# A change to a kernel

A Trainium2 kernel in Tile. Each change is traced through the code before it is run; then its result is given, and at the end why.

## The inputs

From the reference program:

~~~python
D_MODEL = 1024
BATCH = 1
SEQ = 512
DEPTH = 2
GRID_W = 64
CTX_LEN = 256
HEAD_DIM = 64
NORM_EPS = 1e-6
POOL_WIDTH = D_MODEL // 4
POOL_WINDOWS = (2, 4, 8, 16)
POOL_GROUP = POOL_WIDTH // 4
GLA_WIDTH = D_MODEL // 4
GLA_DK = 64
GLA_DV = 64
GLA_HEADS = GLA_WIDTH // GLA_DV
GLA_GATE_RANK = 16
GLA_GATE_NORM = 16.0
GLA_CHUNK = 64
ATTN_WIDTH = D_MODEL // 2
ATTN_Q_HEADS = ATTN_WIDTH // HEAD_DIM
ATTN_KV_HEADS = ATTN_Q_HEADS // 4
ATTN_KV_WIDTH = ATTN_KV_HEADS * HEAD_DIM
Q_BLOCK = 128
ROPE_THETA = 10000.0
MLP_HIDDEN = 4 * D_MODEL
IN_SIZES = (POOL_WIDTH,
            GLA_HEADS * GLA_DK, GLA_HEADS * GLA_DK,
            GLA_WIDTH, GLA_WIDTH,
            GLA_GATE_RANK, GLA_GATE_RANK,
            ATTN_WIDTH, ATTN_KV_WIDTH, ATTN_KV_WIDTH)
IN_WIDTH = sum(IN_SIZES)
MIX_WIDTH = POOL_WIDTH + GLA_WIDTH + ATTN_WIDTH
kernel_name = "hybrid_pool_gla_gqa_prefix_dit"
_drawn_inputs = setup_inputs
def setup_inputs(seed: int = 0) -> dict:
    key = jax.random.key(seed)
    ks = jax.random.split(key, 20)
    D = D_MODEL
    nrm = lambda k, shape, scale: jax.random.normal(k, shape, jnp.float32) * scale
    return {
        "x": nrm(ks[0], (BATCH, SEQ, D), 1.0),
        "c": nrm(ks[1], (BATCH, D), 1.0),
        "ctx": nrm(ks[2], (BATCH, CTX_LEN, D), 1.0),
        "c_ctx": nrm(ks[3], (D,), 1.0),
        "w_mod": nrm(ks[4], (DEPTH, D, 6 * D), 0.5 * D ** -0.5),
        "b_mod": nrm(ks[5], (DEPTH, 6 * D), 0.01),
        "g_mix": 1.0 + nrm(ks[6], (DEPTH, D), 0.05),
        "w_in": nrm(ks[7], (DEPTH, D, IN_WIDTH), D ** -0.5),
        "w_pool": nrm(ks[8], (DEPTH, 4, POOL_GROUP, POOL_GROUP), POOL_GROUP ** -0.5),
        "s_pool": 1.0 + nrm(ks[9], (DEPTH, POOL_WIDTH), 0.1),
        "w_gate": nrm(ks[10], (DEPTH, 2, GLA_GATE_RANK, GLA_HEADS * GLA_DK), GLA_GATE_RANK ** -0.5),
        "b_gate": nrm(ks[11], (DEPTH, 2, GLA_HEADS * GLA_DK), 0.1),
        "g_gla": 1.0 + nrm(ks[12], (DEPTH, GLA_DV), 0.05),
        "g_q": 1.0 + nrm(ks[13], (DEPTH, HEAD_DIM), 0.05),
        "g_k": 1.0 + nrm(ks[14], (DEPTH, HEAD_DIM), 0.05),
        "w_out": nrm(ks[15], (DEPTH, MIX_WIDTH, D), MIX_WIDTH ** -0.5),
        "g_mlp": 1.0 + nrm(ks[16], (DEPTH, D), 0.05),
        "w_up": nrm(ks[17], (DEPTH, D, MLP_HIDDEN), D ** -0.5),
        "w_down": nrm(ks[18], (DEPTH, MLP_HIDDEN, D), MLP_HIDDEN ** -0.5),
        "g_final": 1.0 + nrm(ks[19], (D,), 0.05),
    }
def setup_inputs(seed=0):
    import zlib
    import numpy as np
    out = dict(_drawn_inputs(seed))
    spreads = {}
    factors = {'ctx': 2.845,
     'g_mix': 3.336,
     's_pool': 3.017,
     'b_gate': 8.0,
     'g_gla': 8.0,
     'g_q': 8.0,
     'g_k': 8.0,
     'g_mlp': 3.409}
    for name, (base, spread) in spreads.items():
        noise = np.random.default_rng([zlib.crc32(name.encode()), seed]).standard_normal(out[name].shape)
        drawn = base * np.exp(spread * noise) if base else spread * noise
        out[name] = __import__('jax').numpy.asarray(drawn.astype(out[name].dtype))
    for name, factor in factors.items():
        out[name] = (out[name] * factor).astype(out[name].dtype)
    return out
~~~

## The kernel

This version passes the check below. Parts that the changes do not touch are left out, as marked.

~~~python
from contextlib import ExitStack
import numpy as np
import concourse.bass as bass
import concourse.tile as tile
from concourse import mybir
from concourse.masks import make_identity
from concourse._compat import with_exitstack
F32 = mybir.dt.float32
F32R = mybir.dt.float32r
I32 = mybir.dt.int32
AF = mybir.ActivationFunctionType
ALU = mybir.AluOpType
AX = mybir.AxisListType
D = 1024
NL = 512
NC = 256
NT = NL + NC
KT = 8
HID = 4096
EPS = 1e-6
LEVELS = (64, 32, 16, 8, 4, 2, 1)
C_GV, C_GG, C_R, C_AQ = 768, 1024, 1280, 1312
@with_exitstack
def hybrid_kernel(ctx, tc, x, c, cx, c_ctx, w_mod, b_mod, g_mix, w_in, w_pool, s_pool, w_gate, b_gate,
                  g_gla, g_q, g_k, w_out, g_mlp, w_up, w_down, g_final, k_mask, k_rope, k_edge, k_invw, out):
    nc = tc.nc
    V, A, G, T = nc.vector, nc.scalar, nc.gpsimd, nc.tensor
    const = ctx.enter_context(tc.tile_pool(name="const", bufs=1))
    lay = ctx.enter_context(tc.tile_pool(name="lay", bufs=1))
    wp = ctx.enter_context(tc.tile_pool(name="wp", bufs=5))
    sp = ctx.enter_context(tc.tile_pool(name="sp", bufs=32))
    mp = ctx.enter_context(tc.tile_pool(name="mp", bufs=2))
    dp = ctx.enter_context(tc.tile_pool(name="dp", bufs=1, space=bass.MemoryType.DRAM))
    pa = ctx.enter_context(tc.tile_pool(name="pa", bufs=2, space=bass.MemoryType.PSUM))
    pb = ctx.enter_context(tc.tile_pool(name="pb", bufs=3, space=bass.MemoryType.PSUM))
    pc = ctx.enter_context(tc.tile_pool(name="pc", bufs=1, space=bass.MemoryType.PSUM))
    uid = [0]
    def nm(s):
        uid[0] += 1
        return f"{s}_{uid[0]}"
    def slot(s, dt=F32, w=NT):
        return sp.tile([128, w], dt, tag="S", name=nm(s))
    def psA(s):
        return pa.tile([128, 1024], F32, tag="pa", name=nm(s))
    def psB(s):
        return pb.tile([128, 512], F32, tag="pb", name=nm(s))
    def psC(s):
        return pc.tile([128, 512], F32, tag="pc", name=nm(s))
    def sub_lo(lo, full, hi):
        V.tensor_tensor(lo, full, hi.bitcast(F32), ALU.subtract)
    A.preload_act_table_set("natural_log_exp_and_others")
    crow = slot("crow", w=128)[0:16]
    nc.sync.dma_start(crow[0:8], c[0].rearrange("(a b) -> a b", b=128))
    nc.sync.dma_start(crow[8:16], c_ctx.rearrange("(a b) -> a b", b=128))
    ident = const.tile([128, 128], F32, name="ident")
    make_identity(nc, ident)
    mhalf = const.tile([128, 1], F32, name="mhalf")
# ... lines 58 to 65 stand in the diff
        A.activation(tmp, tmp, AF.Ln, bias=one)
        A.activation(tmp, tmp, AF.Exp, scale=-1.0)
        V.tensor_tensor(dst, src, tmp, ALU.mult)
    sstat = const.tile([128, KT, 32], F32, name="sstat")
    V.memset(sstat, 0.0)
    pcv = psB("pcv")
    T.transpose(pcv[:, 0:16], crow, ident[0:16, 0:16])
    cvec = const.tile([128, 16], F32, name="cvec")
    V.tensor_copy(cvec, pcv[:, 0:16])
    stmp = const.tile([128, 16], F32, name="stmp")
# ... lines 76 to 78 left out
    vec = const.tile([128, 2 * NV], F32, name="vec")
    edge = const.tile([128, 2, 2, 8], F32, name="edge")
    invw = const.tile([128, 2], F32, name="invw")
    def load_params(l):
        prow = slot("prow", w=128)[0:NV]
# ... lines 84 to 87 left out
        pv = psB("pv")
        T.transpose(pv[:, 0:NV], prow, ident[0:NV, 0:NV])
        V.tensor_copy(vec[:, l * NV:(l + 1) * NV], pv[:, 0:NV])
    def wload(src):
        shp = [128] + list(src.shape[1:])
        n = int(np.prod(shp[1:]))
        raw = wp.tile([128, n], F32, tag="raw", name=nm("raw"), bufs=3)
        rv = raw.rearrange("p (a b) -> p a b", b=shp[2])
        nc.sync.dma_start(rv, src)
        hi = wp.tile([128, n], F32R, tag="hi", name=nm("whi"))
        lo = wp.tile([128, n], F32R, tag="lo", name=nm("wlo"))
# ... lines 99 to 107 left out
    def wrows(w, r0):
        hi, lo = wload(w[r0:r0 + 128, :].rearrange("p (a n) -> p a n", a=1))
# ... lines 110 to 112 left out
    def modulation_round(l, r, modT, rp=None, rtag="raw", rbufs=3):
        pm = psC("pm")
        for k in range(KT):
            yield
            for h in range(2):
                raw = (rp or wp).tile([128, 1024], F32, tag=rtag, name=nm("rawm"), bufs=rbufs)
                c0 = r * 2048 + h * 1024
# ... lines 120 to 124 left out
        for j in range(4):
            c0 = r * 2048 + j * 512
            nc.scalar.dma_start(brow[32 * j:32 * j + 32], b_mod[l, c0:c0 + 512].partition_broadcast(32))
        V.tensor_tensor(brow, pm, brow, ALU.add)
        pt = psC("pt")
        for cc in range(4):
            T.transpose(pt[:, cc * 128:(cc + 1) * 128], brow[:, cc * 128:(cc + 1) * 128], ident)
# ... lines 132 to 135 left out
                for jj in range(2):
                    row = 32 * (jj + (2 if r == 2 else 0)) + s
                    nc.scalar.dma_start(gaD[l, which, s:s + 1, jj * 512:(jj + 1) * 512], brow[row:row + 1, :])
    def mod_vec(modT, idx, s):
        r, j0 = idx // 2, (idx % 2) * 2
        return modT[:, r, j0:j0 + 2, :, s]
    def load_ga(l, which, s):
        t = bp.tile([128, D], F32, tag="ga", name=nm("ga"), bufs=2)
        nc.scalar.dma_start(t, gaD[l, which, s].partition_broadcast(128))
        return t
# ... lines 146 to 155 stand in the diff
        ss = mp.tile([128, 1], F32, tag="ss", name=nm("ss"))
        A.activation(xn, xt, AF.Square, accum_out=ss)
        return xn, rstd_of(ss, D, "rstd")
    def norm_transpose(tiles, getx, hT, sc, sh):
        for t0 in range(0, len(tiles), 2):
            pair = tiles[t0:t0 + 2]
            s = 0 if pair[0] < 4 else 1
            xns = []
            for t in pair:
                xt = getx(t)
                xn, r = norm_rows(xt)
                V.tensor_scalar(xn, xt, r, None, ALU.mult)
                xns.append(xn)
            col = pair[0] * 128
            for k2 in range(0, KT, 2):
                ps = psB("ptr")
                for kk in range(2):
                    for i, xn in enumerate(xns):
                        T.transpose(ps[:, kk * 256 + i * 128:kk * 256 + (i + 1) * 128],
                                    xn[:, (k2 + kk) * 128:(k2 + kk + 1) * 128], ident)
                full = bp.tile([128, 512], F32, tag="full", name=nm("full"), bufs=2)
                for kk in range(2):
# ... lines 178 to 181 left out
                    hi, lo = hT[k]
                    A.activation(hi[:, col:col + 256], f, AF.Copy)
                    (V if kk else G).tensor_tensor(lo[:, col:col + 256], f, hi[:, col:col + 256].bitcast(F32), ALU.subtract)
    def new_hT(s):
        return [(slot(s + "h", F32R), slot(s + "l", F32R)) for _ in range(KT)]
    def passes(wh, wl, hh, hl):
        return ((wh, hh), (wh, hl), (wl, hh))
    def fm_matmul(ps, wk, hT, nk, lat, ctxs):
        for k in range(nk):
            wh, wl = wk(k)
            hh, hl = hT[k]
            for i, (a, b) in enumerate(passes(wh, wl, hh, hl)):
                st, sp_ = (k == 0 and i == 0), (k == nk - 1 and i == 2)
                if lat:
                    T.matmul(ps[:, 0:NL], a, b[:, 0:NL], start=st, stop=sp_)
                if ctxs:
                    T.matmul(ps[:, NL:NT], a, b[:, NL:NT], start=st, stop=sp_)
    def tm_matmul(ps, t, wk, hT, nk, c0=0, n=None):
        for k in range(nk):
            wh, wl = wk(k)
            hh, hl = hT[k]
            sl = slice(t * 128, (t + 1) * 128)
            for i, (a, b) in enumerate(((hh, wh), (hl, wh), (hh, wl))):
                bb = b if n is None else b[:, c0:c0 + n]
# ... lines 206 to 216 stand in the diff
        o = l * NV
        L["spoolT"], L["bgT"] = vec[:, o + 16:o + 18], vec[:, o + 18:o + 22]
        wg = ta.tile([32, 2, 256], F32, tag="wg", name=nm("wg"))
        G.memset(wg, 0.0)
        for d in range(2):
            nc.scalar.dma_start(wg[16 * d:16 * d + 16, d, :], w_gate[l, d])
        wpl = lay.tile([128, 2, 128], F32, tag="wpl", name=nm("wpl"))
        G.memset(wpl, 0.0)
        for g in range(4):
            hh = 64 * (g % 2)
            nc.scalar.dma_start(wpl[hh:hh + 64, g // 2, hh:hh + 64], w_pool[l, g])
        gr = ta.tile([128, 3, 64], F32, tag="gr", name=nm("gr"))
# ... lines 229 to 231 left out
        rq = ta.tile([128, 2, 4, 64], F32, name=nm("rq"))
        for i, dst in ((1, rq), (2, rk)):
            g_ = gr[:, i]
            G.tensor_tensor(dst[:, 0], rk[:, 0], g_.unsqueeze(1).to_broadcast([128, 4, 64]), ALU.mult)
# ... lines 236 to 241 left out
        L.update(mask=mask, wg=wg, wpl=wpl, gr=gr, rq=rq, rk=rk)
# ... lines 243 to 255 left out
    def run(g):
        for _ in g:
            pass
    def merge(main, other, ratio):
        acc = 0.0
        for _ in main:
# ... lines 262 to 274 left out
    MODS = [None, None]
    for l in range(2):
        both = l == 0
# ... lines 278 to 285 left out
        if l == 0:
            xstack = ExitStack()
            bp = xstack.enter_context(tc.tile_pool(name="np", bufs=1))
# ... lines 289 to 294 left out
            for t0 in range(0, 6, 2):
# ... lines 296 to 301 left out
                for k2 in range(0, KT, 2):
# ... lines 303 to 307 left out
                    for kk in range(2):
                        dst = xT[k2 + kk][:, t0 * 128:t0 * 128 + 256]
# ... lines 310 to 317 left out
            for s, c0, c1 in ((0, 0, NL), (1, NL, NT)):
                for k in range(KT):
                    hi, lo = hT[k]
                    f = xT[k]
                    sc_, sh_ = scT[:, 0, s, k:k + 1], shT[:, 0, s, k:k + 1]
# ... lines 323 to 335 left out
        mods = mod_rest(0, MODS[0]) if both else iter(())
        tstack = ExitStack()
        LT = layer_tables(l, tstack.enter_context(tc.tile_pool(name=f"ta{l}", bufs=1)))
        spoolT, bgT, wg, wpl, gr, rq, rk, mask = (
# ... lines 340 to 342 left out
        gp = gstack.enter_context(tc.tile_pool(name=f"gp{l}", bufs=1))
        GU = gp.tile([128, 6, 544], F32, tag="GU", name=nm("GU"))
        def gslot(s, tag, dt=F32, bufs=1, w=NT):
            return gp.tile([128, w], dt, tag=tag, name=nm(s), bufs=bufs)
# ... lines 347 to 356 left out
        gq, gk = [None, None], [None, None]
        for pr in range(2):
            for qk in range(2):
# ... lines 360 to 363 left out
                dst = slot("gk" if isk else "gq")
# ... lines 365 to 372 left out
        rT = gp.tile([32, NT], F32, tag="gt", name=nm("rT"), bufs=6)
        ps = psA("rT")
# ... lines 375 to 387 left out
        def gla_thread():
            ncl = 6 if both else 4
            NA = ncl * 128
            BS = []
            scanm = gslot("scanm", "gt", bufs=6, w=NT + 1)
            G.memset(scanm, 1.0)
            G.memset(scanm[:, 0:NT + 1:128], 0.0)
            for pr in range(2):
                bs = []
                for d in range(2):
                    yield
                    ps = psA("z")
                    lw = wg[:, d, pr * 128:(pr + 1) * 128]
                    T.matmul(ps[:, 0:NL], lw, rT[:, 0:NL], start=True, stop=True)
                    T.matmul(ps[:, NL:NT], lw, rT[:, NL:NT], start=True, stop=True)
                    z = gslot("z", "gt", bufs=6)
                    e = gslot("e", "gt", bufs=6)
                    A.activation(z, ps[:, 0:NT], AF.Identity, bias=bgT[:, 2 * d + pr:2 * d + pr + 1])
                    V.scalar_tensor_tensor(e, z, -1.0, z, ALU.mult, ALU.max)
                    A.activation(e, e, AF.Exp, scale=-1.0)
                    A.activation(e, e, AF.Ln, bias=one)
                    V.scalar_tensor_tensor(z, z, 0.0, e, ALU.min, ALU.subtract)
                    b_ = slot("b")
                    if d == 0:
                        V.tensor_tensor_scan(b_, scanm[:, 0:NT], z, 0.0, ALU.mult, ALU.add)
                    else:
# ... lines 414 to 427 stand in the diff
                    ebl = mp.tile([128, 6], F32, tag="ebl", name=nm("ebl"))
                    A.activation(ebl.unsqueeze(2), bl, AF.Exp, scale=1.0 / 16)
                    kb = gslot("kb", "gt", bufs=6)
                    kb3 = kb.rearrange("p (c i) -> p c i", i=128)
# ... lines 432 to 460 stand in the diff
                        s = LEVELS[li]
                        n = NA // (2 * s)
                        xq = gslot("xq", "gt", bufs=6) if pr == 0 else slot("xq")
                        bF4 = bF[:, 0:NA].rearrange("p (n u s) -> p n u s", u=2, s=s)
                        bB4 = bB[:, 0:NA].rearrange("p (n u s) -> p n u s", u=2, s=s)
                        xq4 = xq[:, 0:NA].rearrange("p (n u s) -> p n u s", u=2, s=s)
                        refF = bF4[:, :, 0, s - 1:s].to_broadcast([128, n, s])
                        refB = bB4[:, :, 1, 0:1].to_broadcast([128, n, s])
                        G.tensor_tensor(xq4[:, :, 1], bF4[:, :, 1], refF, ALU.subtract)
                        G.tensor_tensor(xq4[:, :, 0], bB4[:, :, 0], refB, ALU.subtract)
                        A.activation(xq[:, 0:NA], xq[:, 0:NA], AF.Exp, scale=1.0 / 16)
                        V.tensor_tensor(xq[:, 0:NA], xq[:, 0:NA], q_[:, 0:NA], ALU.mult)
                        if s > 1:
                            xk = gslot("xk", "gt", bufs=6) if pr == 0 else slot("xk")
                            xk4 = xk[:, 0:NA].rearrange("p (n u s) -> p n u s", u=2, s=s)
                            G.tensor_tensor(xk4[:, :, 0], refF, bF4[:, :, 0], ALU.subtract)
                            G.tensor_tensor(xk4[:, :, 1], refB, bB4[:, :, 1], ALU.subtract)
                            A.activation(xk[:, 0:NA], xk[:, 0:NA], AF.Exp, scale=1.0 / 16)
                            V.tensor_tensor(xk[:, 0:NA], xk[:, 0:NA], k_[:, 0:NA], ALU.mult)
                        else:
# ... lines 481 to 504 stand in the diff
                    A.activation(t_[:, 0:NA], bs[d][:, 0:NA], AF.Exp, scale=1.0 / 16)
                    V.tensor_tensor(t_[:, 0:NA], t_[:, 0:NA], q_[:, 0:NA], ALU.mult)
                    qe.append(t_)
                ot = gslot("o", "gt", bufs=6) if pr == 0 else slot("o")
                for c0, cn in ((0, 4), (4, 2)):
                    if c0 >= ncl:
                        continue
                    ps = psA("o")
                    for ci in range(cn):
                        cc = c0 + ci
# ... lines 515 to 524 stand in the diff
                    ov = ot[:, c0 * 128:(c0 + cn) * 128]
                    pv_ = ps.rearrange("p (h c e) -> p c h e", h=2, e=64)[:, 0:cn]
                    ov4 = ov.rearrange("p (c h e) -> p c h e", h=2, e=64)
                    A.activation(ov4, pv_, AF.Square)
                    ss = mp.tile([128, m], F32, tag="ssg", name=nm("ssg"))
                    V.tensor_reduce(ss, ov.rearrange("p (m e) -> p m e", e=64), AX.X, ALU.add)
                    r = rstd_of(ss, 64, "rsg")
                    V.tensor_tensor(ov4, pv_, r.rearrange("p (c h) -> p c h", h=2).unsqueeze(3).to_broadcast([128, cn, 2, 64]), ALU.mult)
# ... lines 533 to 538 stand in the diff
        pmt = []
        def qview(t, hp):
            c0 = (t % 3) * 256 + (hp % 2) * 128
            return Uq[hp // 2][t // 3][:, c0:c0 + 128]
        def vview(t, kv):
            c0 = (t % 3) * 256 + kv * 128
            return Uv[t // 3][:, c0:c0 + 128]
        def rope_mult(v, tab, tmp, nt, nh):
            for half in range(2):
                for z in range(2):
                    d0 = half * 32 + z * 16
                    s0 = half * 32 + (1 - z) * 16
                    G.tensor_tensor(tmp[:, :, :, d0:d0 + 16], v[:, :, :, s0:s0 + 16],
                                    tab[:, 1, :, d0:d0 + 16].unsqueeze(2).to_broadcast([128, nt, nh, 16]), ALU.mult)
            V.tensor_tensor(v, v, tab[:, 0].unsqueeze(2).to_broadcast([128, nt, nh, 64]), ALU.mult)
            V.tensor_tensor(v, v, tmp, ALU.add)
        def head_norm(v, sq, nh, post=None):
            A.activation(sq, v, AF.Square)
            ss = mp.tile([128, nh], F32, tag="ssa", name=nm("ssa"))
            V.tensor_reduce(ss, sq, AX.X, ALU.add)
            r = rstd_of(ss, 64, "rsa", post)
            V.tensor_tensor(v, v, r.unsqueeze(2).to_broadcast([128, nh, 64]), ALU.mult)
        def a_thread():
# ... lines 562 to 583 left out
            for cb in range(2):
                wk = wcols(W, C_AQ + cb * 256, 256, 2)
                for t in live:
# ... lines 587 to 594 left out
                    if t % 3 == 2 or t == live[-1]:
                        nt = t % 3 + 1
# ... lines 597 to 609 left out
            for bp_ in range(2):
# ... lines 611 to 622 left out
                else:
                    V.tensor_tensor(sb[:, 2:790], sa[:, 1:789], sa[:, 3:791], ALU.add)
                    V.tensor_tensor(sa[:, 4:788], sb[:, 2:786], sb[:, 6:790], ALU.add)
                    V.tensor_tensor(sb[64:128, 8:784], sa[64:128, 4:780], sa[64:128, 12:788], ALU.add)
                for rows, s_ in ((slice(0, 64), sa), (slice(64, 128), sb)):
                    for c0, cn, d0 in (((8, NL, 0), (528, NC, NL)) if both else ((8, NL, 0),)):
                        G.tensor_tensor(s_[rows, c0:c0 + 8], s_[rows, c0:c0 + 8], edge[rows, bp_, 0], ALU.mult)
                        G.tensor_tensor(s_[rows, c0 + cn - 8:c0 + cn], s_[rows, c0 + cn - 8:c0 + cn], edge[rows, bp_, 1], ALU.mult)
                        V.scalar_tensor_tensor(m_[rows, d0:d0 + cn], s_[rows, c0:c0 + cn], invw[rows, bp_:bp_ + 1],
                                               pt[rows, c0:c0 + cn], ALU.mult, ALU.subtract)
                pmt.append(m_)
                yield
        mixT = [None] * KT
        def mix_new(k):
            mixT[k] = (slot("mixh", F32R), slot("mixl", F32R))
            return mixT[k]
        def pool_thread():
            for bp_ in range(2):
                m_ = pmt[bp_]
                hi, lo = mix_new(bp_)
                ps = psA("pool")
                T.matmul(ps[:, 0:NL], wpl[:, bp_], m_[:, 0:NL], start=True, stop=True)
                if both:
                    T.matmul(ps[:, NL:NT], wpl[:, bp_], m_[:, NL:NT], start=True, stop=True)
                V.tensor_scalar(m_[:, 0:N_], ps[:, 0:N_], spoolT[:, bp_:bp_ + 1], None, ALU.mult)
                A.activation(hi[:, 0:N_], m_[:, 0:N_], AF.Copy)
# ... lines 649 to 654 stand in the diff
                T.transpose(ps[:, t * 128:(t + 1) * 128], UKt[0][:, t * 128:(t + 1) * 128], ident)
            for kv in range(2):
                kh, kl = slot("kh", F32R), slot("kl", F32R)
                src = ps[64 * kv:64 * kv + 64, 0:NT]
                A.activation(kh[0:64], src, AF.Copy)
                sub_lo(kl[0:64], src, kh[0:64])
# ... lines 661 to 666 stand in the diff
            for s in range(2 if both else 1):
# ... lines 668 to 674 stand in the diff
                    for i, t in enumerate(tiles):
                        lq = qs[:, t * 128:(t + 1) * 128]
                        sv = sc_[:, i * NC:(i + 1) * NC]
                        T.matmul(sv, lq, kh[:, NL:NT], start=True, stop=False)
# ... lines 679 to 687 stand in the diff
                for t in tiles:
                    lq = qs[:, t * 128:(t + 1) * 128]
                    sc_ = psA("sc")
                    for z0, zn in ((0, NL), (NL, NC)):
# ... lines 692 to 704 stand in the diff
            for s in range(2 if both else 1):
                pts, sm = P[s]
                nt = len(pts)
                kts = list(range(6)) if s == 0 else [4, 5]
                nq = nt * 128
                av_ = psC("av")
                for ki, kt in enumerate(kts):
# ... lines 712 to 719 stand in the diff
                    T.matmul(av_[:, 0:nq], vst, ph[:, 0:nq], start=(ki == 0), stop=False)
# ... lines 721 to 742 stand in the diff
        def q_stack(hp):
            mix_new(4 + hp)
            pq = [psB("qT"), psB("qT")] if both else [psB("qT")]
            for t in live:
                T.transpose(pq[t // 4][:, (t % 4) * 128:(t % 4 + 1) * 128], qview(t, hp), ident)
            for hh in range(2):
                qs = slot("qs", F32R)
                for i, pq_ in enumerate(pq):
                    n0, n1 = (0, NL) if i == 0 else (NL, NT)
                    src = pq_[64 * hh:64 * hh + 64, 0:n1 - n0]
# ... lines 753 to 773 stand in the diff
            for t in live:
# ... lines 775 to 803 stand in the diff
        for p2 in range(len(live) // 2):
            XP[p2] = bp.tile([128, 2, D], F32, tag=f"X{p2}", name=nm("X"))
            t0 = 2 * p2 * 128
            src = xD[t0:t0 + 256] if l else (x[0, t0:t0 + 256] if p2 < 2 else cx[0])
            nc.scalar.dma_start(XP[p2], src.rearrange("(t p) d -> p t d", p=128))
            X[2 * p2], X[2 * p2 + 1] = XP[p2][:, 0], XP[p2][:, 1]
        ga = [load_ga(l, 0, s) for s in range(2 if both else 1)]
        for cb in range(4):
            wk = wcols(w_out[l], cb * 256, 256, 2)
            sl = slice(cb * 256, (cb + 1) * 256)
            pa_ = [psA("op"), psA("op")] if cb % 2 else None
            for p2 in range(len(live) // 2):
                ps = pa_[p2 // 2][:, (p2 % 2) * 512:(p2 % 2) * 512 + 512] if cb % 2 else psB("op")
# ... lines 817 to 820 left out
                V.tensor_tensor(t3, ps.rearrange("p (t d) -> p t d", t=2),
                                ga[0 if p2 < 2 else 1][:, sl].unsqueeze(1).to_broadcast([128, 2, 256]), ALU.mult)
                G.tensor_tensor(XP[p2][:, :, sl], XP[p2][:, :, sl], t3, ALU.add)
        h2 = new_hT("h2")
        norm_transpose(live, lambda t: X[t], h2, [scT[:, 1, s] for s in range(2)], [shT[:, 1, s] for s in range(2)])
        ga = [load_ga(l, 1, s) for s in range(2 if both else 1)]
# ... lines 827 to 838 left out
        mods = iter(())
        if both:
            MODS[1] = mod_tiles(1)
            mods = mod_all(1, MODS[1])
        for b in range(NB):
            act = []
            for i in range(4):
                wk = wcols(w_up[l], b * 512 + i * 128, 128, 1)
                ps = psA("up")
                fm_matmul(ps, wk, h2, KT, True, both)
                r_ = slot("relu")
                A.activation(r_[:, 0:N_], ps[:, 0:N_], AF.Relu)
                ah, al = slot("ah", F32R), slot("al", F32R)
                V.tensor_tensor(r_[:, 0:N_], r_[:, 0:N_], r_[:, 0:N_], ALU.mult)
                A.activation(ah[:, 0:N_], r_[:, 0:N_], AF.Copy)
                sub_lo(al[:, 0:N_], r_[:, 0:N_], ah[:, 0:N_])
                act.append((ah, al))
                next(mods, None)
            if pend is not None:
                down(*pend)
            pend = (act, b)
        run(mods)
        down(*pend)
    gf = bp.tile([128, D], F32, tag="ga", name="gf", bufs=2)
    nc.scalar.dma_start(gf, g_final.partition_broadcast(128))
    for t in range(4):
        xn, r = norm_rows(X[t])
        V.scalar_tensor_tensor(xn, X[t], r, gf, ALU.mult, ALU.mult)
        nc.sync.dma_start(out[0, t * 128:(t + 1) * 128], xn)
# ... lines 868 to 877 stand in the diff
    rope = np.zeros((2, NL, 64), f)
    for half, pos in enumerate((tok // 64, tok % 64)):
        ang = (pos.astype(f)[:, None] * inv).astype(f)
        cs, sn = np.cos(ang).astype(f), np.sin(ang).astype(f)
        o = half * 32
        rope[0, :, o:o + 16] = cs
        rope[0, :, o + 16:o + 32] = cs
        rope[1, :, o:o + 16] = -sn
        rope[1, :, o + 16:o + 32] = sn
    rope = np.ascontiguousarray(rope.reshape(2, 4, 128, 64).transpose(2, 0, 1, 3))
    edge = np.ones((128, 2, 2, 8), f)
    invw = np.zeros((128, 2), f)
    for g, w in enumerate((2, 4, 8, 16)):
        rows = slice(64 * (g % 2), 64 * (g % 2) + 64)
        invw[rows, g // 2] = 1.0 / w
        n = 64
        t = np.arange(n)
# ... lines 895 to 901 stand in the diff
    import concourse.bacc as _bacc
    from concourse.bass_utils import run_bass_kernel_spmd as _run
    nc = _bacc.Bacc("TRN2", target_bir_lowering=False, num_devices=1)
    host = {n: np.ascontiguousarray(inputs[n]) for n in _INS}
    host.update(_constants())
    arrays, args = {}, []
    for name, a in host.items():
# ... lines 909 to 915 stand in the diff
~~~

## The check

Each version is built for the chip and then run in the instruction-level simulator with its race detector on. The run must end, and the outputs must be finite and agree with the reference within bounds. A version can fail by a data race, a semaphore race, a deadlock, NaN or inf, wrong values, a read of memory that it has not written, or a refusal by the build. The simulator fills memory that was never written with NaN and refuses most reads of bytes that still belong to an earlier tile. Tile gives a tile its slot at its first write; tiles of one tag take their slots in the order in which the code first writes them, while other ready work may be reordered; a deadlock over slots is found when the kernel is built. The race detector takes semaphore waits and drains, with what follows from them, as order. Queue order serves between TensorE's matmuls and transposes, except in the row-tile case below; on another engine it does not order a compute instruction's write after an earlier compute instruction's read, whatever the distance. It also counts as data races, when nothing orders them, two engines on one PSUM bank and 32-partition quadrant, reads included; two matmuls from different row tiles of one tiling mode into one bank and quadrant; and two Pool instructions in which different Q7 cores both read or both write the same 16 partitions, the cores being counted from each operand's start partition. A wait on an engine's compute instruction covers its earlier compute instructions. Most reads of SBUF or PSUM bytes last written under another tensor's name are refused, padding included.

## Change 1, to the kernel above

~~~diff
--- before.py
+++ after.py
@@ -58,8 +58,8 @@
     V.memset(mhalf, -0.5)
     one = const.tile([128, 1], F32, name="one")
     V.memset(one, 1.0)
-    zero = const.tile([128, 1], F32, name="zero")
-    V.memset(zero, 0.0)
+    epsc = const.tile([128, 1], F32, name="epsc")
+    V.memset(epsc, EPS)
     def silu(dst, src, tmp):
         V.tensor_scalar(tmp, src, -87.0, None, ALU.max)
         A.activation(tmp, tmp, AF.Exp, scale=-1.0)
@@ -146,10 +146,19 @@
     def rstd_of(ss, n, tag, post=None):
         w = ss.shape[1]
         r = mp.tile([128, w], F32, tag=tag, name=nm(tag))
-        G.tensor_scalar(r, ss, 1.0 / n, EPS, ALU.mult, ALU.add)
-        G.tensor_tensor(r, r, mhalf.to_broadcast([128, w]), ALU.pow)
+        if w == 1:
+            G.tensor_scalar(r, ss, 1.0 / n, EPS, ALU.mult, ALU.add)
+            G.tensor_tensor(r, r, mhalf, ALU.pow)
+            return r
+        u = mp.tile([128, w], F32, tag=tag + "u", name=nm(tag))
+        A.activation(r, ss, AF.Ln, scale=1.0 / n, bias=epsc)
+        A.activation(r, r, AF.Exp, scale=-0.5)
+        V.tensor_scalar(ss, ss, 1.0 / n, EPS, ALU.mult, ALU.add)
+        V.scalar_tensor_tensor(u, r, -0.5, ss, ALU.mult, ALU.mult)
+        V.tensor_tensor(u, u, r, ALU.mult)
+        V.scalar_tensor_tensor(r, u, 1.5, r, ALU.add, ALU.mult)
         if post is not None:
-            G.tensor_scalar(r, r, post, None, ALU.mult)
+            V.tensor_scalar(r, r, post, None, ALU.mult)
         return r
     def norm_rows(xt, tag="xn"):
         xn = bp.tile([128, D], F32, tag=tag, name=nm(tag), bufs=2)
@@ -206,11 +215,8 @@
                 T.matmul(ps, a[:, sl], bb, start=(k == 0 and i == 0), stop=(k == nk - 1 and i == 2))
     def layer_tables(l, ta):
         L = {}
-        mask = ta.tile([128, 7, 128], mybir.dt.uint8, name=nm("mask"))
-        mraw = slot("mraw", I32)
-        nc.scalar.dma_start(mraw, k_mask)
-        G.tensor_copy(mask[:, 0:6], mraw.rearrange("p (n i) -> p n i", i=128))
-        G.tensor_copy(mask[:, 6], ident)
+        mask = ta.tile([128, 5, 32], I32, name=nm("mask"))
+        nc.scalar.dma_start(mask, k_mask)
         rk = ta.tile([128, 2, 4, 64], F32, name=nm("rk"))
         nc.scalar.dma_start(rk, k_rope)
         L["gmixT"], L["gmlpT"] = vec[:, l * NV:l * NV + 8], vec[:, l * NV + 8:l * NV + 16]
@@ -414,14 +420,13 @@
                         V.tensor_tensor_scan(b_[:, ::-1], scanm[:, 1:NT + 1][:, ::-1], z[:, ::-1], 0.0, ALU.mult, ALU.add)
                     bs.append(b_)
                 BS.append(bs)
-            for pr in range(2):
-                q_, k_ = gq[pr], gk[pr]
-                bs = BS[pr]
-                bF, bB = bs
-                S0 = {}
+            S0 = [{}, {}]
+            ATS = [None, None]
+            def states(pr):
+                k_ = gk[pr]
                 for d in range(2):
                     yield
-                    b_ = bs[d]
+                    b_ = BS[pr][d]
                     b3 = b_.rearrange("p (c i) -> p c i", i=128)
                     edgec = 127 if d == 0 else 0
                     bl = b3[:, :, edgec:edgec + 1]
@@ -432,29 +437,35 @@
                     V.tensor_tensor(kb3, bl.to_broadcast([128, 6, 128]), b3, ALU.subtract)
                     A.activation(kb, kb, AF.Exp, scale=1.0 / 16)
                     V.tensor_tensor(kb, kb, k_, ALU.mult)
-                    kbT = slot("kbT") if pr else gslot("kbT", "kbT")
+                    kbT = slot("kbT")
                     ps = psA("kbt")
                     for t in range(6):
                         T.transpose(ps[:, t * 128:(t + 1) * 128], kb[:, t * 128:(t + 1) * 128], ident)
                     A.activation(kbT, ps[:, 0:NT], AF.Copy)
                     order = [4, 5, 0, 1, 2, 3] if d == 0 else [5, 4, 3, 2, 1, 0]
-                    st = gp.tile([128, 5, 64], F32, tag="st", name=nm("st"), bufs=2)
-                    ps = psA("inc")
-                    for i in range(5):
-                        cc = order[i]
-                        T.matmul(ps[:, i * 128:(i + 1) * 128], kbT[:, cc * 128:(cc + 1) * 128],
-                                 GU[:, cc, pr * 128:(pr + 1) * 128], start=True, stop=True)
+                    st = gp.tile([128, 5, 64], F32, tag="st", name=nm("st"), bufs=3)
+                    ps = psB("inc")
                     for i in range(5):
                         cc = order[i]
                         for hh in range(2):
-                            rows = slice(64 * hh, 64 * hh + 64)
-                            inc = ps[rows, i * 128 + 64 * hh:i * 128 + 64 * hh + 64]
-                            if i == 0:
-                                V.tensor_copy(st[rows, 0], inc)
-                            else:
-                                V.scalar_tensor_tensor(st[rows, i], st[rows, i - 1], ebl[rows, cc:cc + 1], inc, ALU.mult, ALU.add)
-                        S0[(d, order[i + 1])] = st[:, i]
-                AT = gp.tile([128, 2, NA // 128, 128], F32, tag="AT", name=nm("AT"))
+                            T.matmul(ps[64 * hh:64 * hh + 64, i * 64:(i + 1) * 64],
+                                     kbT[:, cc * 128 + 64 * hh:cc * 128 + 64 * hh + 64],
+                                     GU[:, cc, pr * 128 + 64 * hh:pr * 128 + 64 * hh + 64], start=True, stop=True)
+                    for i in range(5):
+                        cc = order[i]
+                        inc = ps[:, i * 64:(i + 1) * 64]
+                        if i == 0:
+                            V.tensor_copy(st[:, 0], inc)
+                        else:
+                            V.scalar_tensor_tensor(st[:, i], st[:, i - 1], ebl[:, cc:cc + 1], inc, ALU.mult, ALU.add)
+                        S0[pr][(d, order[i + 1])] = st[:, i]
+            def levels(pr):
+                q_, k_ = gq[pr], gk[pr]
+                bF, bB = BS[pr]
+                at = gp.tile([128, 2, ncl, 128], F32, tag="AT", name=nm("AT"))
+                AT = [at[:, 0], at[:, 1]]
+                ATS[pr] = AT
+                dg = gp.tile([128, 2, ncl, 32], F32, tag="dg", name=nm("dg"))
                 for li in range(8):
                     yield
                     if li < 7:
@@ -481,24 +492,36 @@
                             xk = k_
                     else:
                         xq, xk = q_, k_
-                    for c0, cn in ((0, 4), (4, 2)):
-                        if c0 >= ncl:
-                            continue
-                        ps = psA("att")
-                        for ci in range(cn):
-                            cs = slice((c0 + ci) * 128, (c0 + ci + 1) * 128)
+                    bw = 64 if li == 0 else 32
+                    nb = 128 // bw
+                    ps = psA("att")
+                    for c in range(ncl):
+                        for g in range(nb):
+                            j0 = c * 128 + g * bw
+                            i0 = c * 128 + ((g ^ 1) if li < 2 else g) * bw
                             for hh in range(2):
                                 rows = slice(64 * hh, 64 * hh + 64)
-                                T.matmul(ps[:, hh * 512 + ci * 128:hh * 512 + (ci + 1) * 128], xk[rows, cs], xq[rows, cs],
+                                o0 = hh * 512 + c * bw
+                                T.matmul(ps[g * bw:(g + 1) * bw, o0:o0 + bw], xk[rows, j0:j0 + bw], xq[rows, i0:i0 + bw],
                                          start=True, stop=True)
-                        dst = AT[:, :, c0:c0 + cn]
-                        src = ps.rearrange("p (h c i) -> p h c i", h=2, c=4)[:, :, 0:cn]
-                        if li == 0:
-                            V.tensor_copy(dst, src)
-                        else:
+                    pv_ = ps.rearrange("p (h c i) -> p h c i", h=2, i=bw)[:, :, 0:ncl]
+                    if li < 2:
+                        for g in range(nb):
                             for hh in range(2):
-                                V.copy_predicated(dst[:, hh], mask[:, li - 1].unsqueeze(1).to_broadcast([128, cn, 128]), src[:, hh])
+                                A.activation(AT[hh][g * bw:(g + 1) * bw, :, (g ^ 1) * bw:((g ^ 1) + 1) * bw],
+                                             pv_[g * bw:(g + 1) * bw, hh], AF.Copy)
+                    elif li == 2:
+                        V.tensor_copy(dg, pv_)
+                    else:
+                        mk = mask[:, li - 3].unsqueeze(1).to_broadcast([128, ncl, 32])
+                        for hh in range(2):
+                            V.copy_predicated(dg[:, hh], mk, pv_[:, hh])
+                for g in range(4):
+                    for hh in range(2):
+                        A.activation(AT[hh][32 * g:32 * g + 32, :, 32 * g:32 * g + 32], dg[32 * g:32 * g + 32, hh], AF.Copy)
+            def outputs(pr):
                 yield
+                q_, bs, AT = gq[pr], BS[pr], ATS[pr]
                 qe = []
                 for d in range(2):
                     t_ = gslot("qe", "gt", bufs=6) if pr == 0 else slot("qe")
@@ -515,10 +538,10 @@
                         for hh in range(2):
                             rows = slice(64 * hh, 64 * hh + 64)
                             po = ps[:, hh * 512 + ci * 64:hh * 512 + ci * 64 + 64]
-                            terms = [(AT[:, hh, cc], GU[:, cc, pr * 128 + hh * 64:pr * 128 + hh * 64 + 64])]
+                            terms = [(AT[hh][:, cc], GU[:, cc, pr * 128 + hh * 64:pr * 128 + hh * 64 + 64])]
                             for d in range(2):
-                                if (d, cc) in S0:
-                                    terms.append((qe[d][rows, cc * 128:(cc + 1) * 128], S0[(d, cc)][rows]))
+                                if (d, cc) in S0[pr]:
+                                    terms.append((qe[d][rows, cc * 128:(cc + 1) * 128], S0[pr][(d, cc)][rows]))
                             for i, (a, b) in enumerate(terms):
                                 T.matmul(po, a, b, start=(i == 0), stop=(i == len(terms) - 1))
                     m = cn * 2
@@ -533,6 +556,12 @@
                     ovc = ov.rearrange("p (c e) -> p c e", e=128)
                     gs = GU[:, c0:c0 + cn, 256 + pr * 128:256 + pr * 128 + 128]
                     V.tensor_tensor(gs, gs, ovc, ALU.mult)
+            yield from states(0)
+            yield from levels(0)
+            yield from states(1)
+            yield from outputs(0)
+            yield from levels(1)
+            yield from outputs(1)
         Uq = [[None, None], [None, None]]
         Uv = [None, None]
         UKt = []
@@ -649,6 +678,7 @@
                 G.tensor_tensor(lo[:, 0:N_], m_[:, 0:N_], hi[:, 0:N_].bitcast(F32), ALU.subtract)
                 yield
         kst = []
+        SM, FP = [None, None], [None, None]
         def k_stack():
             ps = psA("kT")
             for t in alltiles:
@@ -661,6 +691,10 @@
                 V.tensor_copy(kh[64:128], kh[0:64].bitcast(F32))
                 V.tensor_copy(kl[64:128], kl[0:64].bitcast(F32))
                 kst.append((kh, kl))
+        def ptile(h, t):
+            if h % 2 == 1 and t < 3:
+                return wp.tile([128, 1024], F32, tag="raw", name=nm("p"), bufs=3)[:, 0:NT]
+            return gslot("p", "gt", bufs=6)
         def softmax_part(h, qs, P):
             kv = h // 4
             kh, kl = kst[kv]
@@ -668,7 +702,10 @@
                 tiles = lat_tiles if s == 0 else [4, 5]
                 kc0, kn = (0, NT) if s == 0 else (NL, NC)
                 pts = []
-                sm = mp.tile([128, 4], F32, tag="sm", name=nm("sm"), bufs=4)
+                hh = h % 2
+                if hh == 0:
+                    SM[s] = mp.tile([128, 4, 2], F32, tag="sm", name=nm("sm"), bufs=4)
+                sm = SM[s]
                 P.append((pts, sm))
                 if s == 1:
                     sc_ = psA("scc")
@@ -679,9 +716,10 @@
                         T.matmul(sv, lq, kl[:, NL:NT], start=False, stop=True)
                     nmx = mp.tile([128, 2], F32, tag="nmx", name=nm("nmx"), bufs=4)
                     V.tensor_reduce(nmx, sc_[:, 0:2 * NC].rearrange("p (t k) -> p t k", t=2), AX.X, ALU.max, negate=True)
+                    pcx = slot("pcx", w=2 * NC)
                     for i in range(2):
-                        p_ = slot("pcx", w=NC) if h == 0 else ap_.tile([128, NC], F32, tag="pcx", name=nm("pcx"), bufs=4)
-                        A.activation(p_, sc_[:, i * NC:(i + 1) * NC], AF.Exp, bias=nmx[:, i:i + 1], accum_out=sm[:, i:i + 1])
+                        p_ = pcx[:, i * NC:(i + 1) * NC]
+                        A.activation(p_, sc_[:, i * NC:(i + 1) * NC], AF.Exp, bias=nmx[:, i:i + 1], accum_out=sm[:, i, hh:hh + 1])
                         pts.append(p_)
                     tiles = []
                     yield
@@ -692,13 +730,13 @@
                         T.matmul(sc_[:, z0:z0 + zn], lq, kh[:, z0:z0 + zn], start=True, stop=False)
                         T.matmul(sc_[:, z0:z0 + zn], lq, kl[:, z0:z0 + zn], start=False, stop=True)
                     sv = sc_[:, 0:NT]
-                    p_ = slot("p") if h % 2 == 0 else ap_.tile([128, NT], F32, tag="p", name=nm("p"), bufs=4)
+                    p_ = ptile(h, t)
                     nmx = mp.tile([128, 1], F32, tag="nmx", name=nm("nmx"), bufs=4)
                     V.tensor_reduce(nmx, sv, AX.X, ALU.max, negate=True)
-                    A.activation(p_, sv, AF.Exp, bias=nmx, accum_out=sm[:, len(pts):len(pts) + 1])
+                    A.activation(p_, sv, AF.Exp, bias=nmx, accum_out=sm[:, len(pts), hh:hh + 1])
                     pts.append(p_)
                     yield
-                V.reciprocal(sm[:, 0:len(pts)], sm[:, 0:len(pts)])
+                V.reciprocal(sm[:, 0:len(pts), hh], sm[:, 0:len(pts), hh])
         def value_part(h, P):
             kv, hh = h // 4, h % 2
             mhi, mlo = mixT[4 + h // 2]
@@ -712,8 +750,8 @@
                     pt_ = psB("pT")
                     for i, p_ in enumerate(pts):
                         T.transpose(pt_[:, i * 128:(i + 1) * 128], p_[:, ki * 128:(ki + 1) * 128], ident)
-                    ph = ap_.tile([128, 512], F32R, tag="ph", name=nm("ph"), bufs=4)
-                    pl = ap_.tile([128, 512], F32R, tag="pl", name=nm("pl"), bufs=4)
+                    ph = wp.tile([128, 1024], F32R, tag="hi", name=nm("ph"))
+                    pl = wp.tile([128, 1024], F32R, tag="lo", name=nm("pl"))
                     A.activation(ph[:, 0:nq], pt_[:, 0:nq], AF.Copy)
                     sub_lo(pl[:, 0:nq], pt_[:, 0:nq], ph[:, 0:nq])
                     vst = vview(kt, kv)
@@ -721,22 +759,24 @@
                     T.matmul(av_[:, 0:nq], vst, pl[:, 0:nq], start=False, stop=(ki == len(kts) - 1))
                     if ki < len(kts) - 1:
                         yield
-                rb_ = psB("rb")
-                for i in range(nt):
-                    T.matmul(rb_[0:64, i * 128:(i + 1) * 128], sm[:, i:i + 1].to_broadcast([128, 64]), ident,
-                             start=True, stop=True)
-                q0 = 0 if s == 0 else NL
-                rows = slice(64 * hh, 64 * hh + 64)
-                other = slice(64 - 64 * hh, 128 - 64 * hh)
-                fc = ap_.tile([128, 512], F32, tag="fc", name=nm("fc"), bufs=2)
-                rb = ap_.tile([128, 512], F32, tag="rb", name=nm("rb"), bufs=2)[rows, 0:nq]
-                f, c2 = fc[rows, 0:nq], fc[other, 0:nq]
+                if hh == 0:
+                    FP[s] = slot("fp", w=nq)
+                f, rows = FP[s], slice(64 * hh, 64 * hh + 64)
+                c2 = slot("c2", w=nq)[rows]
                 A.activation(c2, av_[64:128, 0:nq], AF.Copy)
-                A.activation(rb, rb_[0:64, 0:nq], AF.Copy)
-                V.tensor_tensor(f, av_[0:64, 0:nq], c2, ALU.add)
-                G.tensor_tensor(f, f, rb, ALU.mult)
-                A.activation(mhi[rows, q0:q0 + nq], f, AF.Copy)
-                G.tensor_tensor(mlo[rows, q0:q0 + nq], f, mhi[rows, q0:q0 + nq].bitcast(F32), ALU.subtract)
+                V.tensor_tensor(f[rows], av_[0:64, 0:nq], c2, ALU.add)
+                if hh == 1:
+                    rb_ = psB("rb")
+                    for i in range(nt):
+                        for h2_ in range(2):
+                            T.matmul(rb_[64 * h2_:64 * h2_ + 64, i * 128:(i + 1) * 128],
+                                     sm[:, i, h2_:h2_ + 1].to_broadcast([128, 64]), ident, start=True, stop=True)
+                    q0 = 0 if s == 0 else NL
+                    rb = slot("rb", w=nq)
+                    A.activation(rb, rb_[:, 0:nq], AF.Copy)
+                    G.tensor_tensor(f, f, rb, ALU.mult)
+                    A.activation(mhi[:, q0:q0 + nq], f, AF.Copy)
+                    G.tensor_tensor(mlo[:, q0:q0 + nq], f, mhi[:, q0:q0 + nq].bitcast(F32), ALU.subtract)
                 yield
         pool_ = pool_thread()
         qst = {}
@@ -753,21 +793,45 @@
                     A.activation(qs[0:64, n0:n1], src, AF.Copy)
                     sub_lo(qs[64:128, n0:n1], src, qs[0:64, n0:n1])
                 qst[hp * 2 + hh] = qs
-        def att_start(P):
+        def att_thread():
             k_stack()
             yield
             q_stack(0)
             yield
-            yield from softmax_part(0, qst[0], P)
-        PV = []
-        at_, pre_ = a_thread(), att_start(PV)
+            PV = []
+            yield from softmax_part(0, qst[0], PV)
+            n_s, n_v = (5, 8) if both else (4, 6)
+            for h in range(1, 8):
+                if h % 2 == 0:
+                    q_stack(h // 2)
+                P = []
+                vp = value_part(h - 1, PV)
+                done = 0
+                for i, _ in enumerate(softmax_part(h, qst[h], P)):
+                    want = (i + 1) * n_v // n_s
+                    while done < want:
+                        next(vp, None)
+                        done += 1
+                    yield
+                run(vp)
+                PV = P
+                next(pool_, None)
+                yield
+            yield from value_part(7, PV)
+            run(pool_)
+        at_, att_ = a_thread(), att_thread()
         for i, _ in enumerate(gla_thread()):
-            next(at_, None)
-            if i % 3 == 2:
+            for _ in range(1):
+                next(at_, None)
+            if i >= 22:
+                run(at_)
+                run(mods)
+                for _ in range(2):
+                    next(att_, None)
+            if i % 1 == 1 - 1:
                 next(mods, None)
         run(at_)
         run(mods)
-        run(pre_)
         for pr in range(2):
             hi, lo = mix_new(2 + pr)
             ps = psA("ot")
@@ -775,29 +839,9 @@
                 T.transpose(ps[:, t * 128:(t + 1) * 128], GU[:, t, 256 + pr * 128:384 + pr * 128], ident)
             A.activation(hi[:, 0:N_], ps[:, 0:N_], AF.Copy)
             sub_lo(lo[:, 0:N_], ps[:, 0:N_], hi[:, 0:N_])
+        run(att_)
         gstack.close()
         tstack.close()
-        astack = ExitStack()
-        ap_ = astack.enter_context(tc.tile_pool(name=f"at{l}", bufs=1))
-        for h in range(1, 8):
-            if h % 2 == 1 and h < 7:
-                q_stack(h // 2 + 1)
-            P = []
-            vp = value_part(h - 1, PV)
-            sp_ = softmax_part(h, qst[h], P)
-            n_s, n_v = (5, 8) if both else (4, 6)
-            done = 0
-            for i, _ in enumerate(sp_):
-                want = (i + 1) * n_v // n_s
-                while done < want:
-                    next(vp, None)
-                    done += 1
-            run(vp)
-            PV = P
-            next(pool_, None)
-        run(value_part(7, PV))
-        run(pool_)
-        astack.close()
         xstack = ExitStack()
         bp = xstack.enter_context(tc.tile_pool(name=f"bp{l}", bufs=1))
         X, XP = {}, {}
@@ -868,10 +912,11 @@
     xstack.close()
 def _constants():
     j = np.arange(128)[:, None]
-    i = np.arange(128)[None, :]
-    mask = np.zeros((128, 6, 128), np.int32)
-    for n, s in enumerate(LEVELS[1:]):
+    i = 32 * (j // 32) + np.arange(32)[None, :]
+    mask = np.zeros((128, 5, 32), np.int32)
+    for n, s in enumerate(LEVELS[3:]):
         mask[:, n] = (j // (2 * s) == i // (2 * s)) & (j // s != i // s)
+    mask[:, 4] = j == i
     f = np.float32
     inv = np.power(f(10000.0), -np.arange(0, 32, 2, dtype=f) / f(32.0)).astype(f)
     tok = np.arange(NL)
@@ -895,7 +940,7 @@
         cnt = np.clip(t + w // 2 - 1, 0, n - 1) - np.clip(t - w // 2, 0, n - 1) + 1
         edge[rows, g // 2, 0] = (w / cnt[:8]).astype(f)
         edge[rows, g // 2, 1] = (w / cnt[-8:]).astype(f)
-    return {"k_mask": mask.reshape(128, 768), "k_rope": rope, "k_edge": edge, "k_invw": invw}
+    return {"k_mask": mask, "k_rope": rope, "k_edge": edge, "k_invw": invw}
 _INS = ["x", "c", "ctx", "c_ctx", "w_mod", "b_mod", "g_mix", "w_in", "w_pool", "s_pool", "w_gate", "b_gate",
         "g_gla", "g_q", "g_k", "w_out", "g_mlp", "w_up", "w_down", "g_final"]
 def kernel(**inputs):
@@ -909,7 +954,7 @@
         arrays[f"in_{name}_dram"] = a
         args.append(nc.dram_tensor(f"in_{name}_dram", a.shape, mybir.dt.from_np(a.dtype), kind="ExternalInput").ap())
     args.append(nc.dram_tensor("out_dram", (1, NL, D), F32, kind="ExternalOutput").ap())
-    with tile.TileContext(nc) as tc:
+    with tile.TileContext(nc, schedule_with_timeline_sim=True) as tc:
         hybrid_kernel(tc, *args)
     r = _run(nc, [arrays], core_ids=[0])
     return r.results[0]["out_dram"]
~~~

### Trace

1. Hunks in order.
- `zero` is replaced by `epsc`.
- `rstd_of` for w>1 uses Ln/Exp plus a Newton step, with a new mp tag `tag+"u"`, and overwrites `ss`.
- `mask` becomes I32 [128,5,32], loaded by DMA.
- The GLA loop splits into `states`, `levels` and `outputs`. `kbT` moves to tag S, `st` gets bufs 3, and `inc` moves to psB with 64-partition outputs.
- `levels` uses block matmuls of width 64 or 32 into psA, writes `AT` by ScalarE copies, and adds the tile `dg`.
- `outputs` indexes `AT[hh]`, `S0[pr]`; call order s0, l0, s1, o0, l1, o1.
- `ptile` draws from tags "raw" (3) and "gt" (6). `sm` becomes [128,4,2]. `pcx` moves to tag S.
- `ph` and `pl` move to wp tags "hi" and "lo". `FP`, `c2` and `rb` move to tag S, and normalisation runs once per head pair.
- Attention becomes `att_thread`, interleaved from GLA trip 22. The pool `at{l}` is removed.
- Host mask reshaped; `schedule_with_timeline_sim=True` set.

2. `rstd_of`. With m = ss/n+eps, r0 = exp(-0.5 ln m), u = -0.5·r0·m·r0, and r = (u+1.5)·r0, which is the Newton step for m^-0.5. Ln and Exp belong to the preloaded set. For w == 1 `post` is dropped; the printed w == 1 caller, `norm_rows`, passes none. `ss` is not read after the call in `head_norm` or `outputs`. No printed line still uses `zero`; the omitted lines cannot be checked for it.

3. `states`. The matmul takes lhsT = `kbT[:, cc*128+64*hh : +64]` ([128 tokens, 64]) and 64 columns of v. The output goes to `ps[64*hh:.., i*64..]`, columns 0 to 319 of one bank. These are the diagonal blocks that the old code read. Each matmul has start and stop set, so clearing bits leaves the data intact. K=128 throughout, so there is one row tile. `inc` = `ps[:, i*64:(i+1)*64]` is written on all 128 partitions.

4. `st` slots, bufs=3. Write order is st(0,0), st(0,1), st(1,0), st(1,1). The fourth needs a release by `outputs(0)`, which is coded after `states(1)`. Is there a cycle? In `outputs(0)`, `qe` and `ot` come from "gt". The `kb` tiles of `states(1)` are freed once their transposes finish, and the transposes do not need `st`. `psA("o")` follows `psA("kbt")`, which the copy into `kbT` frees. psB "inc" of (1,1) stays held until st(1,1) is written, while `outputs(0)` uses psA only. The interleaving matters here. Yields: setup i=0..3, s0 4..5, l0 6..13, s1 14..15, o0's yield i=16. The body of o0 runs before i=17, ahead of attention at i=22. Between i=15 and 17 `a_thread` and `mods` advance; their PSUM use is partly in omitted lines. psB has two further slots. Tile may move ready work ahead of the blocked st(1,1) write, so the printed lines form no cycle.

5. `levels`, coverage of AT, partitions j (keys) and columns i (queries).
- li=0, bw=64: g=0 writes AT[0:64, :, 64:128], and g=1 writes AT[64:128, :, 0:64].
- li=1, bw=32: blocks (0,1), (1,0), (2,3), (3,2).
- The final loop writes the diagonals (g,g).

The count of 32-blocks is 8+4+4 = 16, so every element is written before `outputs` reads `AT[hh][:, cc]`. At li=0, `o0 = hh*512 + c*64` reaches at most 384 per bank. The view with i=64 has c=8, sliced to 6, which agrees. At bw=32, c=16, and offsets `c*32` agree.

6. Levels 2 to 7 in `dg`. li=2 (s=16) copies the whole 32×32 block. The cross-half entries are right, and the same-16 entries are overwritten later. li=3..6 use `mask[:, 0..3]` for `LEVELS[3:]` = 8, 4, 2, 1, and li=7 uses `mask[:,4]` = (j==i). Host `i = 32*(j//32)+arange(32)` is the matching column. Exponents are differences toward the reference point, as in the unchanged lines, so they stay finite. `dg` and `at` have one slot each; `levels(1)` is coded after `outputs(0)`, which frees `at`.

7. PSUM banks across row tiles. hh=0 uses `xk[0:64]` into bank 0 (`o0` < 512), and hh=1 uses rows 64:128 into bank 1. The two row tiles never share a bank within a tile. Output partitions start at 0, 32, 64 and 96. The Trainium skill page "TensorE: Matmul & The Clock Gate" lists 0/32/64/96 as tile positions, with the column taken from the output start, so K=64, M=32 at column 96 fits that list. The ScalarE copies read and write the same partition starts. `copy_predicated` has its mask and `dg` in SBUF from partition 0 and one PSUM input.

8. Attention start. l1 yields i=17..24 and o1 yields i=25. Attention advances twice on each of i=22..25, eight steps in all.
- i=22: `k_stack`, `q_stack(0)`.
- i=23: p(h0,t0), p(h0,t1).
- i=24: t2, t3.
- i=25, l=0: ctx scores, then h1 t0 with one value step. For l=1: h1 t0 and t1, with three value steps (6//4=1, 12//4=3).

For pr=1, `xq`, `xk`, `qe` and `ot` use tag S, so "gt" is free for `p`. The GLA transposes of `GU` are coded after o1 finishes and before `run(att_)`.

9. `p` slots. Head 0 takes four "gt". Head 1 takes three "raw" and one "gt", so five "gt" are live. Head 2 needs four "gt" while h1's t3 is live and h0's tiles are released by `run(vp)`: again five of six. Head 3's "raw" tiles wait on `value_part(1)`, which is coded before them. `run(mods)` and `run(at_)` finish before these writes, so no weight stream holds "raw", "hi" or "lo". Each `ph`/`pl` pair is freed by its two matmuls, within five slots.

10. `sm`. An even head allocates SM[s], and the odd head writes column 1 of the same tile. `value_part(odd)` takes `sm` from P, not from the reassigned SM. It reads both columns after both reciprocals. For s=1 only i<2 is written and read. At most four tiles are live during softmax(2): the old two and the new two, equal to bufs=4.

11. `value_part`. `FP[s][0:64]` is written by the even head and `[64:128]` by the odd head before `G.tensor_tensor(f, f, rb)`. `c2` is written and read on `rows`. The add has one PSUM input and one SBUF input. `rb_` rows 64·h2_ carry sm[q,i,h2_] at column q, with K=128 and one row tile. The Pool operands `f`, `rb`, `mhi` and `mlo` all start at partition 0. `q_stack(h//2)` runs at even h, before `qst[h]` is read and before `mixT[4+h//2]` is used.

12. Tag S, 32 slots. At i=22..25 these are live: gq/gk of pr 1 (2), BS[1] (2), xq/xk or qe/ot (3), kst (4), qs (2), pcx, pmt (2), and Uq/Uv/UKt if they are slots. With hT finished, that is near 23. Late in attention, 16 mixT plus kst 4, qs 1, FP 2, c2, rb and pcx give about 26. The allocation lines of Uq and Uv are omitted, so the exact total cannot be formed. `q_stack(3)` frees the last Uq, and the estimates stay under 32.

13. SBUF. `dg` adds 1536 B, `st` 1280 B, and the u tags under 300 B. `kbT` gives back 3072 B, and `mask` shrinks from 896 B to 640 B. The net change is near zero, and pool `at{l}` is gone.

14. Weighing. No printed line gives a fault certain on every schedule. The possible ones are a slot deadlock on `st` or tag S, then a builder refusal of the 32-wide tiles. The riskiest new access is the read of `AT[hh][:, cc]` from a tile filled piecewise. It is closed by the diagonal copy `A.activation(AT[hh][32*g:32*g+32, :, 32*g:32*g+32], dg[...])`, together with the li<2 copies. The version is forecast to pass.

Verdict before the run: it passes the check (chance of passing: 57 in 100).

### Result

The version passed the check.

## Why change 1 passed

A near version failed with a data race:

~~~text
PsumBankConflict: PSUM bank conflict (core 0): PE WRITE(att_219_1464) and the earlier PE WRITE(att_219_1464) both use PSUM bank 2, partitions 0-31, and nothing orders them: the earlier instruction is PE instruction #786 and engine PE is only synchronized with PE instructions through #785. PSUM collision: two Tensor Engine matmuls from different row tiles (stationary operands at SBUF partitions 0 and 64, tiling mode 64x64) write the same PSUM bank quadrant (partitions 0-63 and 0-63) without ordering. The PE array runs different row tiles of one tiling mode concurrently; on trn2 this is NRT error 1004 (PSUM_COLLISION) at 4 or more fp32 columns per matmul and silently wrong sums at 1-2 columns. [cut]
~~~

From that version to this one:

~~~diff
--- before.py
+++ after.py
@@ -495,5 +495,5 @@
                     bw = 64 if li == 0 else 32
                     nb = 128 // bw
-                    ps = psA("att") if bw * 2 * ncl > 512 else psB("att")
+                    ps = psA("att")
                     for c in range(ncl):
                         for g in range(nb):
@@ -502,8 +502,8 @@
                             for hh in range(2):
                                 rows = slice(64 * hh, 64 * hh + 64)
-                                o0 = (hh * ncl + c) * bw
+                                o0 = hh * 512 + c * bw
                                 T.matmul(ps[g * bw:(g + 1) * bw, o0:o0 + bw], xk[rows, j0:j0 + bw], xq[rows, i0:i0 + bw],
                                          start=True, stop=True)
-                    pv_ = ps[:, 0:2 * ncl * bw].rearrange("p (h c i) -> p h c i", h=2, i=bw)
+                    pv_ = ps.rearrange("p (h c i) -> p h c i", h=2, i=bw)[:, :, 0:ncl]
                     if li < 2:
                         for g in range(nb):
@@ -514,6 +514,7 @@
                         V.tensor_copy(dg, pv_)
                     else:
-                        mk = mask[:, li - 3].unsqueeze(1).to_broadcast([128, 2 * ncl, 32])
-                        V.copy_predicated(dg.rearrange("p h c i -> p (h c) i"), mk, pv_.rearrange("p h c i -> p (h c) i"))
+                        mk = mask[:, li - 3].unsqueeze(1).to_broadcast([128, ncl, 32])
+                        for hh in range(2):
+                            V.copy_predicated(dg[:, hh], mk, pv_[:, hh])
                 for g in range(4):
                     for hh in range(2):
~~~

The weakest place is the `att` matmuls in `levels`. Their stationary operands `xk[rows, j0:j0 + bw]` start at SBUF partition 0 for hh=0 and 64 for hh=1, so they are two row tiles, and both write the same output partitions. The Trainium skill page "PSUM — Partial Sum Buffer" states that two row tiles of one tiling mode writing one bank and quadrant raise a collision, and the message agrees.

`o0 = hh * 512 + c * bw` on the two-bank `psA("att")` keeps them apart: hh=0 ends by column 384 of the first bank, and hh=1 starts at 512. The kernel before the change had the same protection through `hh * 512 + ci * 128`.

The near version used `o0 = (hh * ncl + c) * bw`. With ncl=6, bw=64, c=0, g=0, hh=0 writes columns 0:64 and hh=1 writes 384:448. Both lie in one bank, on partitions 0-63. This is likely the reported pair, matching "64x64" and "SBUF partitions 0 and 64". Its one-bank `psB("att")` would put both heads in one bank whenever chosen (not run). The simulator pass does not settle behaviour on the chip.

The trace in hindsight. Step 7 decided it: hh=0 goes to the tile's first bank and hh=1 to its second. Step 14 ranked the piecewise fill of `AT` as the riskiest access, while the near version broke on the bank split. Steps 2 (`zero`), 4 (PSUM use of `a_thread` and `mods`) and 12 (Uq, Uv, UKt) rested on left-out lines. The late count of 26 in step 12 omits the two Uv tiles that `vview` still reads, if they are slots of tag S, and the u-tag size in step 13 was a guess. The result settles these for the build and simulator: no slot deadlock on `st` or tag S, no use of `zero` on a line that ran, and the 32-wide tiles are accepted.

To carry over. When matmul outputs are repacked in PSUM and the stationary operands start at different SBUF partitions (0 and 64) in one tiling mode, compute each output's column divided by 512 and confirm that the row tiles never meet in one bank and quadrant with nothing ordering them.
